# A change to a kernel

A Trainium2 kernel in raw Bass. Each change is traced through the code before it is run; then its result is given, and at the end why.

## The inputs

From the reference program:

~~~python
D_MODEL = 1024
BATCH = 1
SEQ = 512
DEPTH = 1
DEC_BATCH = 1
DEC_SEQ = 64
PAST_LEN = 512
CHUNK = 64
HEAD_DIM = 64
SWA_HEADS = 8
SWA_KV_HEADS = 2
SWA_GROUP = SWA_HEADS // SWA_KV_HEADS
WINDOW = 128
WINDOW_CHUNKS = WINDOW // CHUNK
SB_HEADS = 8
SB_BLOCK = 128
N_BUCKETS = 32
MAX_DISTANCE = 128
D_FF = 4 * D_MODEL
EPS = 1e-6
NEG_INF = -1e30
SWA_Q = SWA_HEADS * HEAD_DIM
SWA_KV = SWA_KV_HEADS * HEAD_DIM
SB_W = SB_HEADS * HEAD_DIM
D_IN = SWA_Q + 2 * SWA_KV + 3 * SB_W + 2 * D_MODEL
SPLITS = (SWA_Q, SWA_Q + SWA_KV, SWA_Q + 2 * SWA_KV, SWA_Q + 2 * SWA_KV + SB_W,
          SWA_Q + 2 * SWA_KV + 2 * SB_W, SWA_Q + 2 * SWA_KV + 3 * SB_W)
kernel_name = "streaming_swa_sink_stickbreak_hybrid_step"
_drawn_inputs = setup_inputs
def setup_inputs(seed: int = 0) -> dict:
    key = jax.random.key(seed)
    ks = jax.random.split(key, 20)
    f = jnp.float32
    def nrm(k, shape, scale):
        return jax.random.normal(k, shape, f) * scale
    swa_cache = min(WINDOW, PAST_LEN)
    return {
        "x_prompt": nrm(ks[0], (BATCH, SEQ, D_MODEL), 1.0),
        "x_sample": nrm(ks[1], (DEC_BATCH, DEC_SEQ, D_MODEL), 1.0),
        "cache_swa_k": nrm(ks[2], (DEPTH, DEC_BATCH, swa_cache, SWA_KV_HEADS, HEAD_DIM), 1.0),
        "cache_swa_v": nrm(ks[3], (DEPTH, DEC_BATCH, swa_cache, SWA_KV_HEADS, HEAD_DIM), 1.0),
        "cache_sb_k": nrm(ks[4], (DEPTH, DEC_BATCH, PAST_LEN, SB_HEADS, HEAD_DIM), 1.0),
        "cache_sb_v": nrm(ks[5], (DEPTH, DEC_BATCH, PAST_LEN, SB_HEADS, HEAD_DIM), 1.0),
        "rel_bias_table": nrm(ks[6], (N_BUCKETS, SWA_HEADS), 0.1),
        "g_norm1": 1.0 + nrm(ks[7], (DEPTH, D_MODEL), 0.05),
        "w_in": nrm(ks[8], (DEPTH, D_MODEL, D_IN), D_MODEL ** -0.5),
        "swa_sinks": nrm(ks[9], (DEPTH, SWA_HEADS), 0.5),
        "w_proj_a": nrm(ks[10], (DEPTH, SWA_Q, D_MODEL), SWA_Q ** -0.5),
        "w_proj_b": nrm(ks[11], (DEPTH, SB_W, D_MODEL), SB_W ** -0.5),
        "w_out": nrm(ks[12], (DEPTH, D_MODEL, D_MODEL), D_MODEL ** -0.5),
        "g_norm2": 1.0 + nrm(ks[13], (DEPTH, D_MODEL), 0.05),
        "w_up": nrm(ks[14], (DEPTH, D_MODEL, D_FF), D_MODEL ** -0.5),
        "w_down": nrm(ks[15], (DEPTH, D_FF, D_MODEL), D_FF ** -0.5),
        "g_final": 1.0 + nrm(ks[16], (D_MODEL,), 0.05),
    }
def setup_inputs(seed=0):
    import zlib
    import numpy as np
    out = dict(_drawn_inputs(seed))
    spreads = {}
    factors = {'cache_sb_k': 2.857, 'rel_bias_table': 8.0, 'swa_sinks': 8.0}
    for name, (base, spread) in spreads.items():
        noise = np.random.default_rng([zlib.crc32(name.encode()), seed]).standard_normal(out[name].shape)
        drawn = base * np.exp(spread * noise) if base else spread * noise
        out[name] = __import__('jax').numpy.asarray(drawn.astype(out[name].dtype))
    for name, factor in factors.items():
        out[name] = (out[name] * factor).astype(out[name].dtype)
    return out
~~~

## The kernel

This version passes the check below. Parts that the changes do not touch are left out, as marked.

~~~python
from contextlib import ExitStack
import numpy as np
import concourse.bass as bass
from concourse import mybir
F32 = mybir.dt.float32
F32R = mybir.dt.float32r
BF16 = mybir.dt.bfloat16
I32 = mybir.dt.int32
ALU = mybir.AluOpType
ACT = mybir.ActivationFunctionType
P = 128
D = 1024
KT = D // P
SEQ, NEW = 512, 64
TOK = SEQ + NEW
HALF = TOK // 2
TT = SEQ // P
PAST, WIN, CH = 512, 128, 64
HD, SBH, SWH, KVH = 64, 8, 8, 2
FF = 4 * D
EPS = 1e-6
SCALE = HD ** -0.5
NEG = -1e30
SIGN = -2 ** 31
QKV = 18
QA, KA, VA, QB, KB, VB = 0, 4, 5, 6, 10, 14
GATES = QKV * P
NB, RELS = 32, 384
BODIES = 28
SBW = 1408
KEYS = SEQ + WIN + NEW
def width(t):
    return P if t < TT else NEW
def build(nc, x_prompt, x_sample, cache_swa_k, cache_swa_v, cache_sb_k, cache_sb_v, rel_table, g1, w_in, sinks,
          w_pa, w_pb, w_out, g2, w_up, w_down, gf, consts, onehot, y_prompt, y_sample, p_swa_k, p_swa_v,
          p_sb_k, p_sb_v, s_swa_k, s_swa_v, s_sb_k, s_sb_v):
    with ExitStack() as ctx:
        def sem(name):
            return ctx.enter_context(nc.semaphore(name))
        base = -(-nc.sbuf_base // 64) * 64
        def at(name, shape, dt, off):
            return nc.alloc_sbuf_tensor_at(name, shape, dt, offset=base + off)
        top = [0]
        def keep(name, shape, dt=F32):
            size = int(np.prod(shape[1:])) * (2 if dt == BF16 else 4)
            t = at(name, shape, dt, top[0])
            top[0] += -(-size // 32) * 32
            return t
        w_hi = keep("w_hi", [P, 4, KT, P], F32R)
        w_lo = keep("w_lo", [P, 4, KT, P], F32R)
        raw = keep("raw", [P, 2, KT, 2 * P])
# ... lines 52 to 56 left out
        ident = keep("ident", [P, P])
        suffix = keep("suffix", [P, P], F32R)
        neg_ones = keep("neg_ones", [P, P], F32R)
        ident_b = keep("ident_b", [P, P], BF16)
        mask2 = keep("mask2", [P, 2 * P], BF16)
        smask = keep("smask", [P, 4 * NEW], BF16)
        gcol = keep("gcol", [P, 2 * KT])
        qscale = keep("qscale", [P, QKV])
        nsink = keep("nsink", [P, SWH])
        ones1 = keep("ones1", [P, 1])
        ss = keep("ss", [P, 8])
        rtok = keep("rtok", [P, 8])
        mx = keep("mx", [P, 2, 2])
        negm = keep("negm", [P, 2, 2])
        snk = keep("snk", [P, 2, 2])
        den = keep("den", [P, 2, 2])
        rden = keep("rden", [P, 2, 2])
        wk = top[0]
        def work(name, shape, off, dt=F32):
            return at(name, shape, dt, wk + off)
# ... lines 77 to 102 left out
        frow = work("frow", [SWH, RELS], 94976)
        oneh = work("oneh", [NB, RELS], 97024)
        table = work("table", [NB, SWH], 99072)
        x_rows = work("x_rows", [P, TT + 1, D], 61952)
        junk = work("junk", [P, D], 82432)
        rrep = work("rrep", [P, TT + 1, P], 86528)
        cst = work("cst", [P, 448], 89088)
        grow = work("grow", [2 * KT, P], 99200)
        mg = work("mg", [P, 2, 2, TOK], 0)
        h_hi = work("h_hi", [P, KT, TOK], 0, F32R)
        h_lo = work("h_lo", [P, KT, TOK], 18432, F32R)
        sq_sum = work("sq_sum", [P, TOK], 36864)
        sq = work("sq", [P, 2, TOK], 39168)
# ... lines 116 to 120 left out
        pan = ctx.enter_context(nc.psum_tensor("pan", [P, 2, 2, 512], F32))
        att = ctx.enter_context(nc.psum_tensor("att", [P, 4, 512], F32))
        x_spill = nc.dram_tensor("x_spill", [P, KT, TOK], F32, kind="Internal").ap()
        toep = nc.dram_tensor("toep", [SWH, P, RELS], F32, kind="Internal").ap()
        raw_in = [sem("raw_in0"), sem("raw_in1")]
        w_hi_ready, w_lo_ready = sem("w_hi_ready"), sem("w_lo_ready")
        tile_out = sem("tile_out")
        tile_taken = sem("tile_taken")
        x_in = [sem(f"x_in{t}") for t in range(TT + 1)]
        const_in = sem("const_in")
        consts_ready = sem("consts_ready")
        gcol_out, gcol_ready = sem("gcol_out"), sem("gcol_ready")
        xT_out, xT_ready, h_hi_ready, h_ready = sem("xT_out"), sem("xT_ready"), sem("h_hi_ready"), sem("h_ready")
        ss_ready, ss_out, mean_ready, root_ready, rtok_ready = sem("ss_ready"), sem("ss_out"), sem("mean_ready"), sem("root_ready"), sem("rtok_ready")
        rrep_ready, rms_out, rms_ready = sem("rrep_ready"), sem("rms_out"), sem("rms_ready")
        spilled = sem("spilled")
        frow_out, frow_ready, toep_out, bias_in = sem("frow_out"), sem("frow_ready"), sem("toep_out"), sem("bias_in")
# ... lines 138 to 147 left out
        gate_ready, ma_gated = sem("gate_ready"), sem("ma_gated")
        mf_ready, m_hi_ready, m_ready = sem("mf_ready"), sem("m_hi_ready"), sem("m_ready")
        x_back = sem("x_back")
        sq_ready, sq_added, h2_hi_ready, h2_ready = sem("sq_ready"), sem("sq_added"), sem("h2_hi_ready"), sem("h2_ready")
        uf_ready, u_hi_ready, u_ready = sem("uf_ready"), sem("u_hi_ready"), sem("u_ready")
        xo_out, xo_ready, gf_in, y_ready_v, y_ready_a = sem("xo_out"), sem("xo_ready"), sem("gf_in"), sem("y_ready_v"), sem("y_ready_a")
        zero_ready = sem("zero_ready")
        stored = sem("stored")
        def sw_cols(t):
            return slice(0, WIN + NEW) if t == TT else slice(P, 2 * P) if t == 0 else slice(0, 2 * P)
        def proj_tile(n):
            return 4 * (n // 4) + 2 * (n % 2) + (n // 2) % 2
        def halves(ap):
            return ap.rearrange("p (h t) -> p h t", h=2)
        def pan_out(buf):
            return pan[:, buf, :, 0:HALF]
        def att_wide(pair):
            return att[:, 2 * pair:2 * pair + 2, :].rearrange("p b n -> p (b n)")[:, 0:TOK]
        def first_panel(b):
            return b * 4 + 2
        def slot4(j):
            return (j + 2) % 4
        BANK = {"A": 0, "B": 512, "C": 1024}
        PROMPT_W = {"A": 512, "B": 512, "C": 384}
        SAMPLE_W = {"A": 512, "B": 512, "C": 256}
        PROMPT_KB = {0: (0, 0, 0, 512), 1: (2, 1024, 128, 384), 2: (1, 512, 256, 256), 3: (1, 768, 256, 256)}
        SAMPLE_KB = {0: (0, 0), 1: (0, 256), 2: (1, 512), 3: (1, 768), 4: (2, 1024)}
        PROMPT_ORDER, SAMPLE_ORDER = "BCA", "CBA"
        SW_ORDER = [TT, 0, 1, 2, 3]
        block = ctx.enter_context(nc.Block())
        @block.sync
        def _(sp_):
            def load(slot, d, view, free):
                if free is not None:
                    sp_.wait_ge(w_lo_ready, free)
                for h in range(2):
                    sp_.dma_start(raw[:, slot, 4 * h:4 * h + 4, :], view(h)).then_inc(raw_in[slot], 16)
            def wide(w, c):
                v = w.rearrange("(k p) n -> p k n", p=P)
                return lambda h: v[:, 4 * h:4 * h + 4, bass.ts(c, 256)]
            def proj(w, c):
                v = w.rearrange("(k p) n -> p k n", p=P)
                return lambda h: v[:, :, c * 512 + 256 * h:c * 512 + 256 * h + 256]
            for t in range(TT):
                sp_.dma_start(x_rows[:, t, :], x_prompt[t * P:(t + 1) * P, :]).then_inc(x_in[t], 16)
            sp_.dma_start(x_rows[0:NEW, TT, :], x_sample).then_inc(x_in[TT], 16)
            load(0, 0, wide(w_in, 0), None)
            load(1, 1, wide(w_in, 1), None)
            load(0, 2, wide(w_in, 2), 2)
            sp_.dma_start(ckaR[:], cache_swa_k).then_inc(ca_in, 16)
            sp_.wait_ge(frow_ready, 1)
            sp_.dma_start(toep, frow[:].unsqueeze(1).to_broadcast([SWH, P, RELS])).then_inc(toep_out, 16)
            sp_.wait_ge(toep_out, 16)
            sp_.wait_ge(h_ready, KT)
            sp_.wait_ge(ss_ready, TT + 1)
            sp_.dma_start(bias[:], bass.AP(toep.tensor, P - 1, [[RELS - 1, P], [P * RELS, SWH], [1, 2 * P]])).then_inc(bias_in, 16)
            sp_.wait_ge(rms_ready, 1)
            sp_.dma_start(vaR[:, TT, :], cache_swa_v).then_inc(ca_in, 16)
# ... lines 206 to 257 left out
        def _(pool):
            def split(slot, rs, j, ready):
                pool.wait_ge(w_hi_ready, ready)
                nc.gpsimd.tensor_tensor(w_lo[:, slot, :, :], raw[:, rs, :, j * P:(j + 1) * P],
                                        w_hi[:, slot, :, :].bitcast(F32), ALU.subtract).then_inc(w_lo_ready, 1)
            split(0, 0, 0, 1)
            split(1, 0, 1, 2)
            with pool.Fori(0, 7) as b:
                for j in range(4):
                    split(slot4(j), 1 - j // 2, j % 2, first_panel(b) + j + 1)
            with pool.Fori(7, 9) as b:
                for j in range(4):
                    split(slot4(j), 1 - j // 2, j % 2, first_panel(b) + j + 1)
                    pool.wait_ge(gate_ready, (b - 7) * 4 + j + 1)
                    nc.gpsimd.tensor_tensor(m_a[:, (b - 7) * 4 + j, :], m_a[:, (b - 7) * 4 + j, :],
                                            gate[:, (b - 7) * 4 + j, :], ALU.mult).then_inc(ma_gated, 1)
            with pool.Fori(9, BODIES) as b:
                for j in range(4):
                    split(slot4(j), 1 - j // 2, j % 2, first_panel(b) + j + 1)
        @block.scalar
        def _(act):
            def round_w(panel, j, loads):
                act.wait_ge(raw_in[1 - j // 2], loads * 32)
                act.wait_ge(tile_out, 2 * panel - 6)
                nc.scalar.activation(w_hi[:, slot4(j), :, :], raw[:, 1 - j // 2, :, (j % 2) * P:(j % 2 + 1) * P],
                                     ACT.Copy).then_inc(w_hi_ready, 1)
            def round_at(n):
                act.wait_ge(raw_in[n // 2 % 2], (n // 4 + 1) * 32)
                act.wait_ge(tile_out, 2 * n - 6)
                nc.scalar.activation(w_hi[:, n % 4, :, :], raw[:, n // 2 % 2, :, (n % 2) * P:(n % 2 + 1) * P], ACT.Copy).then_inc(w_hi_ready, 1)
            def round_next(b, j):
                round_w(first_panel(b) + 4 + j, j, b + 2 + (j // 2))
            act.dma_start(table[:], rel_table).then_inc(const_in, 16)
            act.dma_start(oneh[:], onehot).then_inc(const_in, 16)
            act.dma_start(cst[:], consts).then_inc(const_in, 16)
            act.dma_start(grow[0:KT, :], g1.rearrange("(k p) -> k p", p=P)).then_inc(const_in, 16)
            act.dma_start(grow[KT:2 * KT, :], g2.rearrange("(k p) -> k p", p=P)).then_inc(const_in, 16)
            act.dma_start(nsink[:], sinks.unsqueeze(0).to_broadcast([P, SWH])).then_inc(const_in, 16)
            act.wait_ge(frow_out, 1)
            nc.scalar.activation(frow[:], att[0:SWH, 3, 0:RELS], ACT.Copy).then_inc(frow_ready, 1)
            act.wait_ge(zero_ready, 1)
            for t in range(TT + 1):
                n = width(t)
                act.wait_ge(x_in[t], 16)
                if t:
                    act.wait_ge(ss_ready, t)
                nc.scalar.activation(junk[0:n, :], x_rows[0:n, t, :], ACT.Square, accum_out=ss[0:n, t:t + 1]).then_inc(ss_ready, 1)
            act.wait_ge(raw_in[0], 32)
            for j in range(2):
                nc.scalar.activation(w_hi[:, j, :, :], raw[:, 0, :, j * P:(j + 1) * P], ACT.Copy).then_inc(w_hi_ready, 1)
            act.wait_ge(gcol_ready, 1)
            for k in range(KT):
                act.wait_ge(xT_ready, k + 1)
                nc.scalar.activation(a_hi[:, k, :], xT[:, k, :], ACT.Copy, scale=gcol[:, k:k + 1]).then_inc(h_hi_ready, 1)
            act.wait_ge(mean_ready, 1)
            nc.scalar.activation(rtok[:, 0:TT + 1], ss[:, 0:TT + 1], ACT.Sqrt).then_inc(root_ready, 1)
            act.preload_act_table_set("natural_log_exp_and_others")
            act.wait_ge(raw_in[1], 32)
            for j in range(2):
                nc.scalar.activation(w_hi[:, 2 + j, :, :], raw[:, 1, :, j * P:(j + 1) * P], ACT.Copy).then_inc(w_hi_ready, 1)
            for n in range(4, 11):
                round_at(n)
            for i in range(2):
                for q in range(2):
                    def g(n):
                        return i * 10 + (5 * q + n)
                    def exps(n):
                        w, r = width(SW_ORDER[n]), (5 * q + n) % 2
                        ks = sw_cols(SW_ORDER[n])
                        act.wait_ge(snk_ready, g(n) + 1)
                        for e in range(2):
                            nc.scalar.activation(s_sw[0:w, r, e, ks], s_sw[0:w, r, e, ks], ACT.Exp, bias=negm[0:w, r, e:e + 1],
                                                 accum_out=den[0:w, r, e:e + 1])
                        nc.scalar.activation(snk[0:w, r, :], snk[0:w, r, :], ACT.Exp).then_inc(exp_ready, 1)
                    def take_pT(n):
                        t, r = SW_ORDER[n], (5 * q + n) % 2
                        act.wait_ge(pT_out, g(n) + 1)
                        if t == TT:
                            for kb, kn in ((0, P), (1, NEW)):
                                last = nc.scalar.activation(pT[0:kn, r, 2 * kb:2 * kb + 2, 0:NEW],
                                                            att[0:kn, 2, kb * 256:kb * 256 + 256].rearrange("p (e n) -> p e n", e=2)[:, :, 0:NEW], ACT.Copy)
                        else:
                            lo = 256 if t == 0 else 0
                            last = nc.scalar.activation(pT[:, r, lo // P:, :].rearrange("p a n -> p (a n)"), att[:, 2, lo:], ACT.Copy)
                        last.then_inc(pT_ready, 1)
# ... lines 343 to 357 left out
            for j in range(4):
                act.wait_ge(ckT_out, j + 1)
                nc.scalar.activation(cKT[:, j, :], att[:, 2 + j % 2, :], ACT.Copy).then_inc(ckT_ready, 1)
            round_at(21)
            for t in range(TT + 1):
# ... lines 363 to 365 left out
            def sb_logs(u, order, wid):
                for n, bank in enumerate(order):
                    cs = slice(BANK[bank], BANK[bank] + wid[bank])
                    act.wait_ge(nabs_ready, u * 3 + n + 1)
                    nc.scalar.activation(sp[:, cs], sp[:, cs], ACT.Exp).then_inc(e_ready, 1)
                    if n:
                        ln(u, n - 1, order, wid)
                ln(u, 2, order, wid)
            def ln(u, n, order, wid):
                cs = slice(BANK[order[n]], BANK[order[n]] + wid[order[n]])
                act.wait_ge(e_ready, u * 3 + n + 1)
                nc.scalar.activation(sp[:, cs], sp[:, cs], ACT.Ln, bias=1.0).then_inc(l_ready, 1)
            def sb_weights(u, order, wid):
                for n, bank in enumerate(order):
                    act.wait_ge(tail_out, u * 3 + n + 1)
                    nc.scalar.activation(sp[:, BANK[bank]:BANK[bank] + wid[bank]], att[:, BANK[bank] // 512, 0:wid[bank]],
                                         ACT.Exp).then_inc(a_ready, 1)
# ... lines 383 to 390 left out
            def sigmoids(i):
                for j in range(4):
                    act.wait_ge(tile_taken, 2 * (first_panel(i + 5) + j) + 2)
                    gt = gate[:, (i % 2) * 4 + j, :]
                    nc.scalar.activation(gt, gt, ACT.Sigmoid).then_inc(gate_ready, 1)
            def sb_pair(i, with_gates):
                for q in range(2):
                    u = i * 2 + (2 + q)
                    sb_logs(u, PROMPT_ORDER, PROMPT_W)
                    round_next(i + 5, 2 * q)
                    if q == 0 and with_gates:
                        sigmoids(i - 1)
                        act.preload_act_table_set("natural_log_exp_and_others")
                    sb_weights(u, PROMPT_ORDER, PROMPT_W)
                    round_next(i + 5, 2 * q + 1)
                    act.wait_ge(sbo_out, u + 1)
                    nc.scalar.activation(ob_hi[q * HD:(q + 1) * HD, i, 0:SEQ], att[0:HD, 3, :], ACT.Copy).then_inc(sbo_hi, 1)
# ... lines 408 to 411 left out
            for n in range(KT):
                act.wait_ge(mf_ready, n + 1)
                nc.scalar.activation(a_hi[:, proj_tile(n), :], mg[:, n % 2, 1, :], ACT.Copy).then_inc(m_hi_ready, 1)
                if n % 2:
                    round_next(9, n // 2)
            for n in range(KT):
                act.wait_ge(tile_taken, 2 * (first_panel(10) + n) + 2)
                nc.scalar.activation(h_hi[:, n, :], xT[:, n, :], ACT.Copy, scale=gcol[:, KT + n:KT + n + 1]).then_inc(h2_hi_ready, 1)
                act.wait_ge(sq_added, n + 1)
                nc.scalar.activation(sq[:, n % 2, :], xT[:, n, :], ACT.Square).then_inc(sq_ready, 1)
                round_next(10 + n // 4, n % 4)
            def root(n):
                act.wait_ge(mean_ready, n)
                nc.scalar.activation(rtok[:, 0:TT + 1], ss[:, 0:TT + 1], ACT.Sqrt).then_inc(root_ready, 1)
            def up_body(c, i, norm=False):
                for j in range(4):
                    round_next(c * 4 + i + 12, j)
                    if norm and j == 0:
                        root(2)
                    act.wait_ge(uf_ready, c * 8 + i * 4 + (j + 1))
                    nc.scalar.activation(a_hi[:, i * 4 + j, :], up_f[:, j % 2, :], ACT.Copy).then_inc(u_hi_ready, 1)
            act.preload_act_table(ACT.Sqrt)
            up_body(0, 0, norm=True)
# ... lines 435 to 442 left out
            for n in range(KT):
# ... lines 444 to 446 left out
                if n >= 2:
                    act.wait_ge(sq_added, 10 + n)
                nc.scalar.activation(sq[:, n % 2, :], xT[:, n, :], ACT.Square).then_inc(sq_ready, 1)
            root(3)
            act.wait_ge(rtok_ready, 3)
            for t in (1, 3):
                nc.scalar.activation(x_out[:, t, :], x_out[:, t, :], ACT.Copy, scale=rtok[:, t:t + 1]).then_inc(y_ready_a, 1)
        @block.vector
        def _(dve):
            dve.wait_ge(const_in, 6 * 16)
            nc.vector.memset(ss[:], 1.0).then_inc(zero_ready, 1)
            nc.vector.tensor_copy(ident[:], cst[:, 0:P])
            nc.vector.memset(ones1[:], 1.0).then_inc(consts_ready, 1)
            nc.vector.tensor_copy(suffix[:], cst[:, P:2 * P])
            nc.vector.memset(neg_ones[:].bitcast(F32), -1.0)
            nc.vector.tensor_copy(ident_b[:], cst[:, 0:P])
            nc.vector.memset(mask2[:, 0:P], NEG)
            nc.vector.tensor_copy(mask2[:, P:2 * P], cst[:, 2 * P:3 * P])
            for h in range(4):
                nc.vector.tensor_copy(smask[:, h * NEW:(h + 1) * NEW], cst[:, 3 * P:3 * P + NEW])
            for first, last_, value in ((0, 4, SCALE), (4, 6, 1.0), (6, 10, SCALE), (10, QKV, 1.0)):
                nc.vector.memset(qscale[:, first:last_], value)
            nc.vector.tensor_scalar(nsink[:], nsink[:], -1.0, None, ALU.mult).then_inc(consts_ready, 1)
            dve.wait_ge(gcol_out, 1)
            nc.vector.tensor_copy(gcol[:], att[:, 2, 0:2 * KT]).then_inc(gcol_ready, 1)
            def h_low(k):
                dve.wait_ge(h_hi_ready, k + 1)
                dve.wait_ge(xT_ready, k + 1)
                nc.vector.scalar_tensor_tensor(out=a_lo[:, k, :], in0=xT[:, k, :], scalar=gcol[:, k:k + 1],
                                               in1=a_hi[:, k, :].bitcast(F32), op0=ALU.mult, op1=ALU.subtract).then_inc(h_ready, 1)
            dve.wait_ge(gcol_ready, 1)
            for k in range(KT):
                dve.wait_ge(xT_out, k + 1)
                nc.vector.tensor_copy(xT[:, k, :], att_wide(k % 2)).then_inc(xT_ready, 1)
                if k:
                    h_low(k - 1)
            h_low(KT - 1)
            def token_rms(n, spread=True):
                dve.wait_ge(root_ready, n)
                nc.vector.reciprocal(rtok[:, 0:TT + 1], rtok[:, 0:TT + 1]).then_inc(rtok_ready, 1)
                dve.wait_ge(rtok_ready, n)
                if spread:
                    out = (rrep, rrep2)[n - 1]
                    nc.vector.tensor_copy(out[:], rtok[:, 0:TT + 1].unsqueeze(2).to_broadcast([P, TT + 1, P])).then_inc(rrep_ready, 1)
                    dve.wait_ge(rms_out, n)
                    nc.vector.tensor_copy(rms[:], att_wide(0)).then_inc(rms_ready, 1)
                    dve.wait_ge(rms_ready, n)
            dve.wait_ge(ss_ready, TT + 1)
            nc.vector.tensor_scalar(ss[:, 0:TT + 1], ss[:, 0:TT + 1], 1.0 / D, EPS, ALU.mult, ALU.add).then_inc(mean_ready, 1)
            token_rms(1)
            def take_qkv(panel, tile, buf):
                dve.wait_ge(tile_out, 2 * panel + 2)
                nc.vector.scalar_tensor_tensor(out=halves(qkvT[:, tile, :]), in0=pan_out(buf), scalar=qscale_of(tile),
                                               in1=halves(rms[:]), op0=ALU.mult, op1=ALU.mult).then_inc(tile_taken, 2)
            def qscale_of(tile):
                return qscale[:, bass.ds(tile, 1)] if not isinstance(tile, int) else qscale[:, tile:tile + 1]
            for n in range(4):
# ... lines 504 to 529 left out
                    def g(n):
                        return i * 10 + (5 * q + n)
# ... lines 532 to 547 left out
                    def norm(n):
                        t, r = SW_ORDER[n], (5 * q + n) % 2
                        w, ks = width(t), sw_cols(t)
                        dve.wait_ge(exp_ready, g(n) + 1)
                        nc.vector.tensor_tensor(den[0:w, r, :], den[0:w, r, :], snk[0:w, r, :], ALU.add).then_inc(den_ready, 1)
                        dve.wait_ge(den_ready, g(n) + 1)
                        nc.vector.reciprocal(rden[0:w, r, :], den[0:w, r, :]).then_inc(rden_ready, 1)
                        dve.wait_ge(rden_ready, g(n) + 1)
                        for e in range(2):
                            last = nc.vector.tensor_scalar(s_sw[0:w, r, e, ks], s_sw[0:w, r, e, ks], rden[0:w, r, e:e + 1], None, ALU.mult)
                        last.then_inc(p_ready, 1)
                    def outputs(n):
                        w, c0 = width(SW_ORDER[n]), SW_ORDER[n] * P
                        dve.wait_ge(swo_out, g(n) + 1)
                        for e in range(2):
                            last = nc.vector.tensor_copy(oa_hi[e * HD:(e + 1) * HD, i * 2 + q, c0:c0 + w], att[0:HD, 3, e * P:e * P + w])
                        last.then_inc(swo_hi, 1)
                        dve.wait_ge(swo_hi, g(n) + 1)
                        for e in range(2):
                            cols = oa_hi[e * HD:(e + 1) * HD, i * 2 + q, c0:c0 + w]
                            last = nc.vector.tensor_tensor(oa_lo[e * HD:(e + 1) * HD, i * 2 + q, c0:c0 + w],
                                                           att[0:HD, 3, e * P:e * P + w], cols.bitcast(F32), ALU.subtract)
                        last.then_inc(swo_taken, 1)
                    def panel(j):
                        n = 7 + 4 * i + 2 * q + j
                        take_qkv(n, n, n % 2)
# ... lines 574 to 624 left out
            def stage(i):
                nc.vector.tensor_copy(k_st[:], qkvT[:, i + KB, 0:SEQ])
                nc.vector.tensor_copy(q_st[:], qkvT[:, i + QB, 0:SEQ]).then_inc(sb_staged, 1)
# ... lines 628 to 644 left out
            def m_low(n):
                dve.wait_ge(m_hi_ready, n + 1)
                nc.vector.tensor_tensor(a_lo[:, proj_tile(n), :], mg[:, n % 2, 1, :], a_hi[:, proj_tile(n), :].bitcast(F32),
                                        ALU.subtract).then_inc(m_ready, 1)
# ... lines 649 to 669 left out
            def mean(n):
                dve.wait_ge(ss_out, n)
                nc.vector.tensor_scalar(ss[:, 0:TT], att[:, 0, 0:TT], 1.0 / D, EPS, ALU.mult, ALU.add)
                nc.vector.tensor_scalar(ss[0:NEW, TT:TT + 1], att[0:NEW, 0, TT:TT + 1], 1.0 / D, EPS, ALU.mult, ALU.add).then_inc(mean_ready, 1)
            mean(1)
            token_rms(2)
            def up_body(c, i):
                for j in range(4):
                    dve.wait_ge(tile_out, 2 * (first_panel(c * 4 + i + 12) + j) + 2)
                    nc.vector.tensor_tensor(halves(up_t[:, j % 2, :]), pan_out(j % 2), halves(rms[:]), ALU.mult).then_inc(tile_taken, 2)
                    dve.wait_ge(tile_taken, 2 * (first_panel(c * 4 + i + 12) + j) + 2)
                    nc.vector.scalar_tensor_tensor(out=up_f[:, j % 2, :], in0=up_t[:, j % 2, :], scalar=0.0, in1=up_t[:, j % 2, :],
                                                   op0=ALU.max, op1=ALU.mult).then_inc(uf_ready, 1)
                    dve.wait_ge(u_hi_ready, c * 8 + i * 4 + (j + 1))
                    nc.vector.tensor_tensor(a_lo[:, i * 4 + j, :], up_f[:, j % 2, :], a_hi[:, i * 4 + j, :].bitcast(F32),
                                            ALU.subtract).then_inc(u_ready, 1)
# ... lines 686 to 696 left out
            def take_rows(n):
                b0 = 2 * (n % 2)
                dve.wait_ge(xo_out, n + 1)
                gn = gf_b[:, n * P:(n + 1) * P]
                nc.vector.tensor_tensor(x_out[:, 0:TT, n * P:(n + 1) * P], att[:, b0, :].rearrange("p (t f) -> p t f", t=TT),
                                        gn.unsqueeze(1).to_broadcast([P, TT, P]), ALU.mult)
                nc.vector.tensor_tensor(x_out[0:NEW, TT, n * P:(n + 1) * P], att[0:NEW, b0 + 1, 0:P], gn[0:NEW, :], ALU.mult).then_inc(xo_ready, 1)
            for n in range(KT):
                dve.wait_ge(tile_out, 2 * (first_panel(26) + n) + 2)
                nc.vector.tensor_tensor(halves(xT[:, n, :]), pan_out(n % 2), halves(xT[:, n, :]), ALU.add).then_inc(tile_taken, 2)
                dve.wait_ge(sq_ready, KT + n + 1)
                dve.wait_ge(sq_added, 11 + n)
                nc.vector.tensor_tensor(sq_sum[:], sq_sum[:], sq[:, n % 2, :], ALU.add).then_inc(sq_added, 1)
                if n:
                    take_rows(n - 1)
# ... lines 712 to 715 left out
            for t in (0, 2, 4):
                w = width(t)
                nc.vector.tensor_scalar(x_out[0:w, t, :], x_out[0:w, t, :], rtok[0:w, t:t + 1], None, ALU.mult).then_inc(y_ready_v, 1)
        @block.tensor
        def _(pe):
            def mm3(out, wh, wl, xh, xl, first, last):
                for n, (w, x) in enumerate(((wh, xh), (wh, xl), (wl, xh))):
                    for h in range(2):
                        got = nc.tensor.matmul(out[:, h, 0:HALF], w, x[:, h * HALF:(h + 1) * HALF],
                                               start=first and n == 0, stop=last and n == 2)
                return got
            def panel(number, slot, buf, hi, lo, ks=range(KT), part=(0, KT), ready=None, taken=True):
                if part[0] == 0:
                    pe.wait_ge(w_lo_ready, number + 1)
                    if taken:
                        pe.wait_ge(tile_taken, 2 * number - 2)
                for n in range(*part):
                    k = ks[n]
                    if ready:
                        pe.wait_ge(ready[0], ready[1] + n + 1)
                    got = mm3(pan[:, buf, :, :], w_hi[:, slot, k, :], w_lo[:, slot, k, :], hi[:, k, :], lo[:, k, :], n == 0, n == KT - 1)
                if part[1] == KT:
                    got.then_inc(tile_out, 2)
            def half_panel(number, c2, slot, hi, lo, last=None):
                if c2 == 0:
                    pe.wait_ge(w_lo_ready, number + 1)
                pe.wait_ge(tile_taken, 2 * number - 1 + c2)
                for k in range(4):
                    if last and k == 3:
                        pe.wait_ge(*last)
                    got = mm3(pan[:, c2, :, :], w_hi[:, slot, 4 * c2 + k, :], w_lo[:, slot, 4 * c2 + k, :], hi[:, k, :], lo[:, k, :], k == 0, k == 3)
                got.then_inc(tile_out, 1)
            pe.wait_ge(const_in, 6 * 16)
            nc.tensor.matmul(att[0:SWH, 3, 0:RELS], table[:], oneh[:], start=True, stop=True).then_inc(frow_out, 1)
            pe.wait_ge(consts_ready, 1)
            nc.tensor.transpose(att[:, 2, 0:2 * KT], grow[:], ident[0:2 * KT, 0:2 * KT]).then_inc(gcol_out, 1)
            for k in range(KT):
                for t in range(TT + 1):
                    n = width(t)
                    if k == 0:
                        pe.wait_ge(x_in[t], 16)
                    if t == 0 and k == 1:
                        pe.wait_ge(frow_ready, 1)
                        pe.wait_ge(gcol_ready, 1)
                    if t == 0 and k >= 2:
                        pe.wait_ge(xT_ready, k - 1)
                    got = nc.tensor.transpose(att_wide(k % 2)[:, t * P:t * P + n], x_rows[0:n, t, k * P:(k + 1) * P], ident[0:n, 0:n])
                got.then_inc(xT_out, 1)
            panel(0, 0, 0, a_hi, a_lo, ready=(h_ready, 0), taken=False)
            def spread_rms(n, rep):
                pe.wait_ge(rrep_ready, n)
                for t in range(TT + 1):
                    w = width(t)
                    got = nc.tensor.matmul(att_wide(0)[:, t * P:t * P + w], rep[0:w, t, :], ident[0:w, 0:w], start=True, stop=True)
                got.then_inc(rms_out, 1)
            pe.wait_ge(xT_ready, KT)
            pe.wait_ge(h_hi_ready, KT)
            spread_rms(1, rrep)
            panel(1, 1, 1, a_hi, a_lo, taken=False)
            for n in range(2, 7):
                panel(n, n % 4, n % 2, a_hi, a_lo)
            pe.wait_ge(tile_taken, 12)
            pe.wait_ge(rms_ready, 1)
            pe.wait_ge(ca_in, 32)
            for t in range(TT):
# ... lines 781 to 783 left out
            nc.tensor.transpose(att[0:NEW, 1, 2 * P:3 * P], qkvT[:, KA, SEQ:TOK], ident[:])
            nc.tensor.transpose(att[:, 1, 3 * P:4 * P], ckaR[:], ident[:]).then_inc(va_out, 1)
            pe.wait_ge(va_rows, 3)
            pe.wait_ge(sw_staged, 1)
            for i in range(2):
                for q in range(2):
                    def g(n):
                        return i * 10 + (5 * q + n)
# ... lines 792 to 803 left out
                    def key_blocks(t):
                        return [(0, TT, P), (1, TT + 1, NEW)] if t == TT else [(1, 0, P)] if t == 0 else [(0, t - 1, P), (1, t, P)]
                    def transpose_p(n):
                        t, r = SW_ORDER[n], (5 * q + n) % 2
                        w = width(t)
                        pe.wait_ge(p_ready, g(n) + 1)
                        if g(n):
                            pe.wait_ge(pT_ready, g(n))
                        for kb, _, kn in key_blocks(t):
                            for e in range(2):
                                c = (2 * kb + e) * P
                                got = nc.tensor.transpose(att[0:kn, 2, c:c + w], s_sw[0:w, r, e, kb * P:kb * P + kn], ident[0:w, 0:w])
                        got.then_inc(pT_out, 1)
                    def values(n):
                        t, r = SW_ORDER[n], (5 * q + n) % 2
                        w, blocks = width(t), key_blocks(t)
                        pe.wait_ge(pT_ready, g(n) + 1)
                        if g(n):
                            pe.wait_ge(swo_taken, g(n))
                        for m, (kb, vt, kn) in enumerate(blocks):
                            got = nc.tensor.matmul(att[0:HD, 3, 0:256].rearrange("p (e n) -> p e n", e=2)[:, :, 0:w],
                                                   vaR[0:kn, vt, i * HD:(i + 1) * HD], pT[0:kn, r, 2 * kb:2 * kb + 2, 0:w], start=m == 0, stop=m == len(blocks) - 1)
                        got.then_inc(swo_out, 1)
                    def part(j, ks):
                        n = 7 + 4 * i + 2 * q + j
                        panel(n, n % 4, n % 2, a_hi, a_lo, part=ks)
# ... lines 830 to 849 left out
            def rows(first, t, bank):
                n = width(t)
                for f in range(4):
                    got = nc.tensor.transpose(att[0:n, bank, f * P:(f + 1) * P], qkvT[:, first + f, t * P:t * P + n], ident[:])
                got.then_inc(rows_out, 1)
# ... lines 855 to 867 left out
            panel(QKV - 1, (QKV - 1) % 4, (QKV - 1) % 2, a_hi, a_lo)
            pe.wait_ge(tile_taken, 2 * QKV)
            pe.wait_ge(krows_ready, TT + 1)
            for t in range(TT + 1):
# ... lines 872 to 874 left out
            def acc(out, lhsT, rhs, start=False, stop=False):
                return nc.tensor.matmul(out, lhsT, rhs, start=start, stop=stop, skip_group_check=True)
# ... lines 877 to 889 left out
            def tails(u, order, banks):
                for n, bank in enumerate(order):
                    pe.wait_ge(sp_split, u * 3 + (n + 1))
                    for out, terms in banks[bank]:
                        for m, (matrix, lo, c, w) in enumerate(terms):
                            for part in (sp_hi, sp_lo):
                                got = acc(out[:, lo:lo + w], matrix[:], part[:, c:c + w], stop=m == len(terms) - 1 and part is sp_lo)
                    got.then_inc(tail_out, 1)
# ... lines 898 to 905 left out
                prompt_tails["ABC"[bank]].append((att[:, bank, c % 512:c % 512 + w],
                                                  [(suffix if k2 == kb else neg_ones, PROMPT_KB[k2][2] - q0, PROMPT_KB[k2][1], PROMPT_KB[k2][3])
                                                   for k2 in range(kb, 4)]))
            for u in range(2):
                if u == 0:
                    pe.wait_ge(ckT_ready, 4)
                    pe.wait_ge(consts_ready, 2)
                    pe.wait_ge(vrows_ready, TT + 1)
                else:
                    pe.wait_ge(a_ready, 3)
                sample_scores(u)
                half_panel(18 + 2 * u, 0, slot4(2 * u), oa_hi, oa_lo)
                half_panel(18 + 2 * u, 1, slot4(2 * u), oa_hi, oa_lo)
# ... lines 919 to 931 left out
            def prompt_scores(q):
                rows = slice(q * HD, (q + 1) * HD)
                def qk(kb, out, q0, **flags):
                    return acc(out, k_st[rows, kb * P:(kb + 1) * P], q_st[rows, q0:SEQ], **flags)
# ... lines 936 to 938 left out
                acc(att[:, 1, 256:512], ident_b[:], mask2[:])
                qk(3, att[:, 1, 384:512], 384, stop=True).then_inc(z_out, 1)
                qk(1, att[:, 2, 0:384], 128, start=True)
                acc(att[:, 2, 0:P], ident_b[:], strict, stop=True).then_inc(z_out, 1)
                qk(0, att[:, 0, :], 0, start=True)
                acc(att[:, 0, 0:P], ident_b[:], strict, stop=True).then_inc(z_out, 1)
            pe.wait_ge(tile_taken, 44)
            with pe.Fori(0, 4) as i:
# ... lines 947 to 971 left out
            def feature_sums(n):
                for t in range(TT + 1):
                    w = width(t)
                    got = nc.tensor.matmul(att[0:w, 0, t:t + 1], sq_sum[:, t * P:t * P + w], ones1[:], start=True, stop=True)
                got.then_inc(ss_out, 1)
# ... lines 977 to 990 left out
            def x_rows_out(n):
                pe.wait_ge(tile_taken, 2 * (first_panel(26) + n) + 2)
                if n >= 2:
                    pe.wait_ge(xo_ready, n - 1)
                for t in range(TT + 1):
                    w, b0 = width(t), 2 * (n % 2)
                    out = att[:, b0, t * P:(t + 1) * P] if t < TT else att[0:NEW, b0 + 1, 0:P]
                    got = nc.tensor.transpose(out, xT[:, n, t * P:t * P + w], ident[:])
                got.then_inc(xo_out, 1)
# ... lines 1000 to 1007 left out
def bucket_onehot():
    rel = np.arange(RELS) - (2 * P - 1)
    half, exact = NB // 2, NB // 4
    n = np.abs(rel)
    nf = np.maximum(n, 1).astype(np.float32)
    large = exact + (np.log(nf / np.float32(exact)) / np.float32(np.log(128 / exact)) * np.float32(half - exact)).astype(np.int32)
    bucket = np.where(rel > 0, half, 0) + np.where(n < exact, n, np.minimum(large, half - 1))
    return (np.arange(NB)[:, None] == bucket[None, :]).astype(np.float32)
def shape_constants():
    k, q = np.arange(P)[:, None], np.arange(P)[None, :]
    return np.concatenate([k == q, -1.0 * (k >= q), NEG * (k >= q), NEG * ((k >= q) | (k >= NEW))[:, 0:NEW]], axis=1).astype(np.float32)
def kernel(**inputs):
# ... lines 1020 to 1038 left out
    args = [nc.dram_tensor(k, v.shape, F32, kind="ExternalInput").ap() for k, v in arrays.items()]
    args += [nc.dram_tensor(f"out_{k}", shape, F32, kind="ExternalOutput").ap() for k, shape, _ in outs]
# ... lines 1041 to 1044 left out
~~~

## The check

Each version is built for the chip and then run in the instruction-level simulator with its race detector on. The run must end, and the outputs must be finite and agree with the reference within bounds. A version can fail by a data race, a semaphore race, a deadlock, NaN or inf, wrong values, a read of memory that it has not written, or a refusal by the build. The simulator fills memory that was never written with NaN and refuses most reads of bytes that still belong to an earlier tile.

## Change 1, to the kernel above

~~~diff
--- before.py
+++ after.py
@@ -66,6 +66,7 @@
         ones1 = keep("ones1", [P, 1])
         ss = keep("ss", [P, 8])
         rtok = keep("rtok", [P, 8])
+        corr = keep("corr", [P, 8])
         mx = keep("mx", [P, 2, 2])
         negm = keep("negm", [P, 2, 2])
         snk = keep("snk", [P, 2, 2])
@@ -106,7 +107,7 @@
         x_rows = work("x_rows", [P, TT + 1, D], 61952)
         junk = work("junk", [P, D], 82432)
         rrep = work("rrep", [P, TT + 1, P], 86528)
-        cst = work("cst", [P, 448], 89088)
+        cst = work("cst", [P, 320], 89088)
         grow = work("grow", [2 * KT, P], 99200)
         mg = work("mg", [P, 2, 2, TOK], 0)
         h_hi = work("h_hi", [P, KT, TOK], 0, F32R)
@@ -126,8 +127,8 @@
         w_hi_ready, w_lo_ready = sem("w_hi_ready"), sem("w_lo_ready")
         tile_out = sem("tile_out")
         tile_taken = sem("tile_taken")
-        x_in = [sem(f"x_in{t}") for t in range(TT + 1)]
-        const_in = sem("const_in")
+        x_in, xs_in = [sem("x_in0"), sem("x_in1")], sem("xs_in")
+        ident_in, grow_in, const_in = sem("ident_in"), sem("grow_in"), sem("const_in")
         consts_ready = sem("consts_ready")
         gcol_out, gcol_ready = sem("gcol_out"), sem("gcol_ready")
         xT_out, xT_ready, h_hi_ready, h_ready = sem("xT_out"), sem("xT_ready"), sem("h_hi_ready"), sem("h_ready")
@@ -151,7 +152,7 @@
         sq_ready, sq_added, h2_hi_ready, h2_ready = sem("sq_ready"), sem("sq_added"), sem("h2_hi_ready"), sem("h2_ready")
         uf_ready, u_hi_ready, u_ready = sem("uf_ready"), sem("u_hi_ready"), sem("u_ready")
         xo_out, xo_ready, gf_in, y_ready_v, y_ready_a = sem("xo_out"), sem("xo_ready"), sem("gf_in"), sem("y_ready_v"), sem("y_ready_a")
-        zero_ready = sem("zero_ready")
+        zero_ready, newton = sem("zero_ready"), sem("newton")
         stored = sem("stored")
         def sw_cols(t):
             return slice(0, WIN + NEW) if t == TT else slice(P, 2 * P) if t == 0 else slice(0, 2 * P)
@@ -188,9 +189,11 @@
             def proj(w, c):
                 v = w.rearrange("(k p) n -> p k n", p=P)
                 return lambda h: v[:, :, c * 512 + 256 * h:c * 512 + 256 * h + 256]
-            for t in range(TT):
-                sp_.dma_start(x_rows[:, t, :], x_prompt[t * P:(t + 1) * P, :]).then_inc(x_in[t], 16)
-            sp_.dma_start(x_rows[0:NEW, TT, :], x_sample).then_inc(x_in[TT], 16)
+            for part in range(2):
+                cols = slice(part * D // 2, (part + 1) * D // 2)
+                sp_.dma_start(x_rows[:, 0:TT, cols], x_prompt.rearrange("(t p) d -> p t d", p=P)[:, :, cols]).then_inc(x_in[part], 16)
+                if part == 0:
+                    sp_.dma_start(x_rows[0:NEW, TT, :], x_sample).then_inc(xs_in, 16)
             load(0, 0, wide(w_in, 0), None)
             load(1, 1, wide(w_in, 1), None)
             load(0, 2, wide(w_in, 2), 2)
@@ -287,31 +290,39 @@
                 nc.scalar.activation(w_hi[:, n % 4, :, :], raw[:, n // 2 % 2, :, (n % 2) * P:(n % 2 + 1) * P], ACT.Copy).then_inc(w_hi_ready, 1)
             def round_next(b, j):
                 round_w(first_panel(b) + 4 + j, j, b + 2 + (j // 2))
+            act.dma_start(ident[:], consts[:, 0:P]).then_inc(ident_in, 16)
+            act.dma_start(grow[0:KT, :], g1.rearrange("(k p) -> k p", p=P)).then_inc(grow_in, 16)
+            act.dma_start(grow[KT:2 * KT, :], g2.rearrange("(k p) -> k p", p=P)).then_inc(grow_in, 16)
+            act.dma_start(nsink[:], sinks.unsqueeze(0).to_broadcast([P, SWH])).then_inc(const_in, 16)
             act.dma_start(table[:], rel_table).then_inc(const_in, 16)
             act.dma_start(oneh[:], onehot).then_inc(const_in, 16)
-            act.dma_start(cst[:], consts).then_inc(const_in, 16)
-            act.dma_start(grow[0:KT, :], g1.rearrange("(k p) -> k p", p=P)).then_inc(const_in, 16)
-            act.dma_start(grow[KT:2 * KT, :], g2.rearrange("(k p) -> k p", p=P)).then_inc(const_in, 16)
-            act.dma_start(nsink[:], sinks.unsqueeze(0).to_broadcast([P, SWH])).then_inc(const_in, 16)
-            act.wait_ge(frow_out, 1)
-            nc.scalar.activation(frow[:], att[0:SWH, 3, 0:RELS], ACT.Copy).then_inc(frow_ready, 1)
+            act.dma_start(cst[:], consts[:, P:]).then_inc(const_in, 16)
             act.wait_ge(zero_ready, 1)
-            for t in range(TT + 1):
-                n = width(t)
-                act.wait_ge(x_in[t], 16)
-                if t:
-                    act.wait_ge(ss_ready, t)
-                nc.scalar.activation(junk[0:n, :], x_rows[0:n, t, :], ACT.Square, accum_out=ss[0:n, t:t + 1]).then_inc(ss_ready, 1)
-            act.wait_ge(raw_in[0], 32)
-            for j in range(2):
-                nc.scalar.activation(w_hi[:, j, :, :], raw[:, 0, :, j * P:(j + 1) * P], ACT.Copy).then_inc(w_hi_ready, 1)
             act.wait_ge(gcol_ready, 1)
+            def squares(n, t):
+                w = width(t)
+                if t == TT:
+                    act.wait_ge(xs_in, 16)
+                elif t == 0:
+                    act.wait_ge(x_in[0], 16)
+                    act.wait_ge(x_in[1], 16)
+                if n:
+                    act.wait_ge(ss_ready, n)
+                nc.scalar.activation(junk[0:w, :], x_rows[0:w, t, :], ACT.Square, accum_out=ss[0:w, t:t + 1]).then_inc(ss_ready, 1)
             for k in range(KT):
                 act.wait_ge(xT_ready, k + 1)
                 nc.scalar.activation(a_hi[:, k, :], xT[:, k, :], ACT.Copy, scale=gcol[:, k:k + 1]).then_inc(h_hi_ready, 1)
+                if k in (1, 3, 5, 7):
+                    squares(k // 2, (TT, 0, 1, 2)[k // 2])
+                if k in (4, 6):
+                    act.wait_ge(raw_in[0], 32)
+                    nc.scalar.activation(w_hi[:, k // 2 - 2, :, :], raw[:, 0, :, (k // 2 - 2) * P:(k // 2 - 1) * P], ACT.Copy).then_inc(w_hi_ready, 1)
+            squares(4, 3)
             act.wait_ge(mean_ready, 1)
             nc.scalar.activation(rtok[:, 0:TT + 1], ss[:, 0:TT + 1], ACT.Sqrt).then_inc(root_ready, 1)
             act.preload_act_table_set("natural_log_exp_and_others")
+            act.wait_ge(frow_out, 1)
+            nc.scalar.activation(frow[:], pan[0:SWH, 1, 0, 0:RELS], ACT.Copy).then_inc(frow_ready, 1)
             act.wait_ge(raw_in[1], 32)
             for j in range(2):
                 nc.scalar.activation(w_hi[:, 2 + j, :, :], raw[:, 1, :, j * P:(j + 1) * P], ACT.Copy).then_inc(w_hi_ready, 1)
@@ -453,22 +464,23 @@
                 nc.scalar.activation(x_out[:, t, :], x_out[:, t, :], ACT.Copy, scale=rtok[:, t:t + 1]).then_inc(y_ready_a, 1)
         @block.vector
         def _(dve):
-            dve.wait_ge(const_in, 6 * 16)
             nc.vector.memset(ss[:], 1.0).then_inc(zero_ready, 1)
-            nc.vector.tensor_copy(ident[:], cst[:, 0:P])
-            nc.vector.memset(ones1[:], 1.0).then_inc(consts_ready, 1)
-            nc.vector.tensor_copy(suffix[:], cst[:, P:2 * P])
-            nc.vector.memset(neg_ones[:].bitcast(F32), -1.0)
-            nc.vector.tensor_copy(ident_b[:], cst[:, 0:P])
-            nc.vector.memset(mask2[:, 0:P], NEG)
-            nc.vector.tensor_copy(mask2[:, P:2 * P], cst[:, 2 * P:3 * P])
-            for h in range(4):
-                nc.vector.tensor_copy(smask[:, h * NEW:(h + 1) * NEW], cst[:, 3 * P:3 * P + NEW])
-            for first, last_, value in ((0, 4, SCALE), (4, 6, 1.0), (6, 10, SCALE), (10, QKV, 1.0)):
-                nc.vector.memset(qscale[:, first:last_], value)
-            nc.vector.tensor_scalar(nsink[:], nsink[:], -1.0, None, ALU.mult).then_inc(consts_ready, 1)
+            nc.vector.memset(ones1[:], 1.0)
             dve.wait_ge(gcol_out, 1)
-            nc.vector.tensor_copy(gcol[:], att[:, 2, 0:2 * KT]).then_inc(gcol_ready, 1)
+            nc.vector.tensor_copy(gcol[:], pan[:, 1, 1, 0:2 * KT]).then_inc(gcol_ready, 1)
+            def constants():
+                dve.wait_ge(ident_in, 16)
+                dve.wait_ge(const_in, 4 * 16)
+                nc.vector.tensor_copy(suffix[:], cst[:, 0:P])
+                nc.vector.memset(neg_ones[:].bitcast(F32), -1.0)
+                nc.vector.tensor_copy(ident_b[:], ident[:])
+                nc.vector.memset(mask2[:, 0:P], NEG)
+                nc.vector.tensor_copy(mask2[:, P:2 * P], cst[:, P:2 * P])
+                for h in range(4):
+                    nc.vector.tensor_copy(smask[:, h * NEW:(h + 1) * NEW], cst[:, 2 * P:2 * P + NEW])
+                for first, last_, value in ((0, 4, SCALE), (4, 6, 1.0), (6, 10, SCALE), (10, QKV, 1.0)):
+                    nc.vector.memset(qscale[:, first:last_], value)
+                nc.vector.tensor_scalar(nsink[:], nsink[:], -1.0, None, ALU.mult).then_inc(consts_ready, 1)
             def h_low(k):
                 dve.wait_ge(h_hi_ready, k + 1)
                 dve.wait_ge(xT_ready, k + 1)
@@ -482,8 +494,17 @@
                     h_low(k - 1)
             h_low(KT - 1)
             def token_rms(n, spread=True):
+                cols = slice(0, TT + 1)
                 dve.wait_ge(root_ready, n)
-                nc.vector.reciprocal(rtok[:, 0:TT + 1], rtok[:, 0:TT + 1]).then_inc(rtok_ready, 1)
+                nc.vector.reciprocal(rtok[:, cols], rtok[:, cols]).then_inc(newton, 1)
+                dve.wait_ge(newton, 3 * n - 2)
+                nc.vector.scalar_tensor_tensor(out=corr[:, cols], in0=rtok[:, cols], scalar=-0.5, in1=rtok[:, cols],
+                                               op0=ALU.mult, op1=ALU.mult).then_inc(newton, 1)
+                dve.wait_ge(newton, 3 * n - 1)
+                nc.vector.tensor_tensor(corr[:, cols], corr[:, cols], ss[:, cols], ALU.mult).then_inc(newton, 1)
+                dve.wait_ge(newton, 3 * n)
+                nc.vector.scalar_tensor_tensor(out=rtok[:, cols], in0=corr[:, cols], scalar=1.5, in1=rtok[:, cols],
+                                               op0=ALU.add, op1=ALU.mult).then_inc(rtok_ready, 1)
                 dve.wait_ge(rtok_ready, n)
                 if spread:
                     out = (rrep, rrep2)[n - 1]
@@ -494,6 +515,7 @@
             dve.wait_ge(ss_ready, TT + 1)
             nc.vector.tensor_scalar(ss[:, 0:TT + 1], ss[:, 0:TT + 1], 1.0 / D, EPS, ALU.mult, ALU.add).then_inc(mean_ready, 1)
             token_rms(1)
+            constants()
             def take_qkv(panel, tile, buf):
                 dve.wait_ge(tile_out, 2 * panel + 2)
                 nc.vector.scalar_tensor_tensor(out=halves(qkvT[:, tile, :]), in0=pan_out(buf), scalar=qscale_of(tile),
@@ -745,22 +767,23 @@
                         pe.wait_ge(*last)
                     got = mm3(pan[:, c2, :, :], w_hi[:, slot, 4 * c2 + k, :], w_lo[:, slot, 4 * c2 + k, :], hi[:, k, :], lo[:, k, :], k == 0, k == 3)
                 got.then_inc(tile_out, 1)
-            pe.wait_ge(const_in, 6 * 16)
-            nc.tensor.matmul(att[0:SWH, 3, 0:RELS], table[:], oneh[:], start=True, stop=True).then_inc(frow_out, 1)
-            pe.wait_ge(consts_ready, 1)
-            nc.tensor.transpose(att[:, 2, 0:2 * KT], grow[:], ident[0:2 * KT, 0:2 * KT]).then_inc(gcol_out, 1)
+            pe.wait_ge(ident_in, 16)
             for k in range(KT):
+                if k % 4 == 0:
+                    pe.wait_ge(x_in[k // 4], 16)
+                if k >= 2:
+                    pe.wait_ge(xT_ready, k - 1)
                 for t in range(TT + 1):
                     n = width(t)
-                    if k == 0:
-                        pe.wait_ge(x_in[t], 16)
-                    if t == 0 and k == 1:
-                        pe.wait_ge(frow_ready, 1)
-                        pe.wait_ge(gcol_ready, 1)
-                    if t == 0 and k >= 2:
-                        pe.wait_ge(xT_ready, k - 1)
+                    if k == 0 and t == TT:
+                        pe.wait_ge(xs_in, 16)
                     got = nc.tensor.transpose(att_wide(k % 2)[:, t * P:t * P + n], x_rows[0:n, t, k * P:(k + 1) * P], ident[0:n, 0:n])
                 got.then_inc(xT_out, 1)
+                if k == 0:
+                    pe.wait_ge(grow_in, 2 * 16)
+                    nc.tensor.transpose(pan[:, 1, 1, 0:2 * KT], grow[:], ident[0:2 * KT, 0:2 * KT]).then_inc(gcol_out, 1)
+            pe.wait_ge(const_in, 4 * 16)
+            nc.tensor.matmul(pan[0:SWH, 1, 0, 0:RELS], table[:], oneh[:], start=True, stop=True).then_inc(frow_out, 1)
             panel(0, 0, 0, a_hi, a_lo, ready=(h_ready, 0), taken=False)
             def spread_rms(n, rep):
                 pe.wait_ge(rrep_ready, n)
@@ -771,6 +794,8 @@
             pe.wait_ge(xT_ready, KT)
             pe.wait_ge(h_hi_ready, KT)
             spread_rms(1, rrep)
+            pe.wait_ge(frow_ready, 1)
+            pe.wait_ge(gcol_ready, 1)
             panel(1, 1, 1, a_hi, a_lo, taken=False)
             for n in range(2, 7):
                 panel(n, n % 4, n % 2, a_hi, a_lo)
@@ -909,7 +934,7 @@
             for u in range(2):
                 if u == 0:
                     pe.wait_ge(ckT_ready, 4)
-                    pe.wait_ge(consts_ready, 2)
+                    pe.wait_ge(consts_ready, 1)
                     pe.wait_ge(vrows_ready, TT + 1)
                 else:
                     pe.wait_ge(a_ready, 3)
~~~

### Trace

1. The diff, in order.
- `corr` [P, 8] F32 is added before `mx`: 32 bytes, and `wk` moves by 32.
- `cst` shrinks from 448 to 320 columns at 89088.
- `x_in` becomes two semaphores; `xs_in`, `ident_in`, `grow_in` and `newton` are new.
- Sync: x_prompt arrives in two column halves, x_sample between them.
- Scalar: `ident` is loaded by DMA; `cst` takes `consts[:, P:]`; the squares interleave with the `a_hi` roundings; the `frow` copy moves after the Sqrt and reads `pan[0:SWH, 1, 0, 0:RELS]`.
- Vector: no initial const wait; `gcol` comes from `pan[:, 1, 1, 0:16]`; `constants()` follows `token_rms(1)`; a Newton step uses `corr`.
- Tensor: x transposes first, the grow transpose after k=0, the frow matmul after the loop; new waits precede `panel(1)`; `consts_ready` 2 becomes 1.

2. Space. `corr` adds 32 bytes per partition. Growth is small; the total depends on left-out lines. `cst` now ends at 89088+1280=90368, inside its old 90880.

3. x loads. `x_rows[:, 0:TT, cols]` and the rearranged prompt are both [128, 4, 512]. x_in[0] and x_in[1] each receive one 16; xs_in one 16. For k=0..3 the PE reads columns 0..511 after x_in[0]; for k=4..7 columns 512..1023 after x_in[1]. The sample row is gated by xs_in at k=0, t=TT and covers all columns. `squares(1, 0)` waits for both halves, and t=1,2,3 follow on the same queue. Every read is behind its DMA.

4. `ident`. The DMA writes it alone now, and the PE waits `ident_in` 16 before the first transpose. The first 128 columns of `consts` are `k == q`, so the values hold. The column offsets in the shortened `cst` are suffix 0:P, strict P:2P and smask 2P:2P+64; 320 = 128+128+64. They agree.

5. Does anything read the constants too early? `constants()` is after `token_rms(1)`. `qscale` is first read by `take_qkv`, later on the vector queue, and its last memset is followed by the nsink op and a wait on `tile_out`. The skill warns that same-engine read-after-write without a semaphore may be stale when consecutive. Here the nsink `tensor_scalar` stands between the memset of `qscale[:, 10:18]` and the first `take_qkv`, which reads column 0 (n=0 in the loop start, body left out), written three memsets earlier. In the former code other work also stood between, with far more distance. Does the race detector need a semaphore between same-engine instructions? The passing code has `nc.vector.memset(ss[:], 1.0)` with waits for the scalar engine, and its `qscale` ordering to the first `take_qkv` passed through waits on other engines that had waited on `consts_ready` only at 1 (before qscale). So there, too, no `consts_ready` 2 wait lay between on the vector queue in the printed lines; `mean` in both versions writes two ranges unfenced but disjoint. What ordered them is the vector queue, strict FIFO per the skill, with intervening instructions. The gap in this version still contains the nsink instruction, so the stale-read case of two consecutive instructions does not occur.

6. `nsink` is used by attention on the vector engine in lines left out, after many waits. `suffix`, `neg_ones`, `ident_b`, `mask2` and `smask` are PE operands gated by `consts_ready` 1, whose sole increment is the last in `constants()`. DVE completes its FIFO, so that covers the earlier writes. `ones1` is written with no increment: its PE reader `feature_sums` runs long after, behind later DVE increments such as `consts_ready`. Fine.

7. Work-region reuse: `cst`, `oneh` and `table` are now read later. `cst` at 89088 is 86528+2560, the end of `rrep`, so no overlap. Which left-out buffers overlie 89088..90368 and 94976..101000? `table` and `oneh` are read by the frow matmul, before `panel(0)` on the PE; `cst` is read by DVE before `take_qkv(0)`. Writes to `qkvT` come after on DVE. `ckaR` is loaded by sync after only `load(0,2)`, hence after w_lo_ready 2, whose second rounding was at k=6. Its address is left out. `bias` waits toep_out, h_ready and ss_ready; `vaR` waits rms_ready, which precedes `constants()`. `vaR` TT and `ckaR` could overlay `cst`, but in the old code `ckaR` was issued with x_rows, grow and cst all ordered only through w_lo_ready 2; the addresses are left out and no guess is made.

8. Bias load against x_rows, junk: it waits ss_ready 5 and h_ready 8; the last x_rows readers are the transposes and squares(4, 3). Both are covered. frow is written after the Sqrt, then toep, so toep_out no longer precedes; the order still holds by the waits.

9. PSUM. Bank index for `pan[:, 1, 1]` holds gcol and `pan[:, 1, 0]` holds frow; different banks. x transposes use att_wide pairs. `panel(0)` uses pan buffer 0. The gcol copy (DVE) reads bank pan[1][1] while the PE writes only att and later pan[1][0]. The frow copy by ACT reads pan[1][0] while the PE works in pan buffer 0. `panel(1)` writes pan buffer 1 after frow_ready 1 and gcol_ready 1. Closed.

10. att pairs: k=0 pair 0, k=1 pair 1, k=2 pair 0 after xT_ready 1, k=7 after xT_ready 6. `spread_rms` writes pair 0 after xT_ready 8. att banks 2 and 3 held gcol and frow before; pair 1 now needs no extra wait.

11. Deadlock. ACT: zero_ready comes from DVE at once; gcol_ready needs gcol_out, which the PE issues after k=0 with grow_in 32. DVE waits gcol_out, copies gcol, then xT. The PE at k=2 needs xT_ready 1: DVE gives it. ACT k=4 waits raw_in[0] 32, loaded by sync without a condition. `h_low(k-1)` needs h_hi_ready k; ACT supplies it. The PE's `const_in` 64 has four DMAs: nsink, table, oneh, cst. DVE needs ss_ready 5, then mean_ready; ACT Sqrt; `token_rms` needs rms_out, after `panel(0)` with h_ready 8, w_lo_ready 1. ACT frow waits frow_out, issued before panel(0). `panel(1)` needs w_lo_ready 2. Sync: load(0,2) after w_lo_ready 2; then frow_ready. raw_in[1] is loaded up front. No cycle.

12. squares counts: n=0..4 over TT,0,1,2,3; ss_ready reaches 5. Waits n before each serialise `junk`. The memset of ss precedes by zero_ready. Row 64..127 of column TT stays 1.0.

13. Newton. y=1/root; corr = -0.5·y·y, times ss (mean+EPS), then (corr+1.5)·y: the right rsqrt step. newton rises three per call: waits 1, 2, 3 at n=1; 4, 5, 6 at n=2; 7, 8, 9 at n=3. The third call's `token_rms(3, False)` is presumably in the left-out end. `ss` still holds the mean at each call, as `mean(n)` writes it. For n≥2 rows 64..127 of column TT hold the first mean, about 1.0/1024+1e-6, matching the Sqrt input; finite. `root(3)` waits mean_ready; `rtok_ready` rises once per call, so ACT's wait on 3 stays right, and rtok is not written after. scalar_tensor_tensor operands are all SBUF starting in partition 0: legal.

14. Semaphore count: old x_in five plus const_in plus zero_ready is 7; new is 2+1+3+2=8. One more; the limit is not approached.

15. Weighing. No fault follows from the printed lines. The riskiest access is the reuse of pan buffer 1 for gcol and frow, closed by `pe.wait_ge(frow_ready, 1)` and `pe.wait_ge(gcol_ready, 1)` before `panel(1, ...)`. The residual doubt is the overlay of late-read `cst`, `oneh`, `table` by buffers whose addresses are left out. A pass is the forecast.

Verdict before the run: it passes the check (chance of passing: 75 in 100).

### Result

The version failed with a data race.

~~~text
RaceCondition: Single-core race (core 0)
READ(qscale_63) without proper synchronization with prior op WRITE(qscale_63) which is DVE instruction #36, but this READ is only synchronized with DVE instructions through #26.
Prior Instruction I-1521 : DVE Memset out=[dt.float32@qscale_63_set:[[18, 128], [1, 4]]] mode=Const constant=1040187392 
Current Instruction I-1527 : DVE TensorScalarPtr out=[dt.float32@qkvT_74_set:[[10368, 128], [1, 576]]] in=[dt.float32@pan_set:[[2048, 128], [512, 2], [1, 288]], dt.float32@qscale_63_set:[[18, 128], [1, 1]], dt.float32@rms_55_set:[[576, 128], [1, 576]]] op0=AluOpType.mult reverse0=False op1=AluOpType.mult reverse1=False apply_transpose=False is_tensor_scalar_addr=False is_scalar_tensor_tensor=True is_tensor_tensor_scan=False negate_second_output=False  update:S[tile_taken]+=2
~~~

## Trying a fix

The message pairs the first `take_qkv` read of `qscale` with DVE write #36 and gives its synchronization as through #26. In the changed vector program, `ss` and `ones1` memsets and the `gcol` copy are #1 to #3, eight `xT` copies and eight `h_low` reach #19, the mean is #20, and `token_rms(1)` is #21 to #26, ending at the `rms` copy. `constants()` is #27 to #40; #36 is `qscale[:, 0:4]` set to SCALE. The old order ran these writes before `token_rms(1)`, whose `rms_ready` wait covered them; moving `constants()` behind it removed that. Step 5 wrongly accepted queue order and intervening instructions. The repair must wait for completion: `consts_ready` rises on #40, so a vector wait directly after `constants()` covers `qscale` and `nsink` for all later vector readers.

~~~diff
--- before.py
+++ after.py
@@ -517,4 +517,5 @@
             token_rms(1)
             constants()
+            dve.wait_ge(consts_ready, 1)
             def take_qkv(panel, tile, buf):
                 dve.wait_ge(tile_out, 2 * panel + 2)
~~~

The wait completes #27 to #40 before any `take_qkv`. Its count is 1, raised once by the nsink `tensor_scalar`, which depends only on earlier work and input DMAs, so no deadlock or space cost arises. The PE wait on the same count already matches. The remaining risk is a hidden overlay: `bias` or `vaR` DMAs no longer follow the late `cst` reads, and their addresses are left out. A pass is more likely than not. Chance of passing: 77 in 100.

The patched version passed the check.

The pass confirms that one vector wait on `consts_ready`, placed after `constants()`, orders the `qscale` writes before `take_qkv`; the patched version was not run on a chip. It cures the fault and keeps every part of the change. It gives up only the overlap between the end of `constants()` and the first `take_qkv`. The forecast's overlay of `cst` by `bias` or `vaR` is a guess at left-out addresses; no race on it was reported.

## Why change 1 failed

The rule comes from the message: a DVE read must be synchronized with the DVE write before it, and queue order alone does not count. Before the change the memsets stood ahead of the `gcol` copy, so `dve.wait_ge(gcol_ready, 1)` already covered them.

The Trainium skill's VectorE page measures stale same-engine reads between consecutive instructions and says one intervening DVE op removes them. Here three memsets and the `nsink` op intervene, so that measured stale read is not to be expected. The same page adds that AWS's compiler treats a same-engine read-after-write as needing a semaphore, so the missing wait is not only the checker's concern.

The trace in hindsight. Step 5 went wrong. It named the right pair, then closed it because "the gap in this version still contains the nsink instruction" and because DVE is strict FIFO. That argues about staleness on the chip. The check asks for a semaphore, and FIFO issue is not completion.

It also took the lack of a `consts_ready` 2 wait on the vector queue to mean that the passing kernel relied on queue order. No wait on that name was needed, since waits on later DVE increments served.

Listing DVE's waits between `constants()` and the first `take_qkv` read would have shown, in the printed lines, only `tile_out`, which the PE raises for panel 0 without waiting for `constants()`. The start of the loop that calls `take_qkv` is left out, but the message's "only synchronized with DVE instructions through #26" shows that no wait there covers #36. The many self-waits in the code, such as `dve.wait_ge(newton, 3 * n)`, pointed at the rule. The closing verdict of step 15 inherits this error. The patched version supplies the missing self-wait.

To carry over. When a change moves same-engine writes later, check that before the first reader on that engine there still stands an explicit drain, or a wait on a compute instruction's increment at or after those writes, or on another engine's increment that itself follows such a wait; FIFO order or intervening instructions do not satisfy this race check.
